# A change to a kernel

A Trainium2 kernel in raw Bass. Each change is traced through the code before it is run; then its result is given, and at the end why.

## The inputs

From the reference program:

~~~python
D_MODEL = 1024
BATCH = 1
SEQ = 256
DEPTH = 2
MLA_HEADS = 6
MLA_Q_RANK = 384
MLA_KV_RANK = 256
MLA_NOPE = 64
MLA_ROPE = 32
MLA_QK = MLA_NOPE + MLA_ROPE
MLA_V = 64
DIFF_HEADS = 4
DIFF_QK = 64
DIFF_V = 2 * DIFF_QK
GQA_HEADS = 6
GQA_KV_HEADS = 2
GQA_GROUP = GQA_HEADS // GQA_KV_HEADS
GQA_DIM = 64
GRID_W = 64
Q_BLOCK = 128
ROPE_THETA = 10000.0
EPS = 1e-6
FFN_HIDDEN = -(-(8 * D_MODEL) // (3 * 256)) * 256
IN_SIZES = [
    MLA_Q_RANK, MLA_KV_RANK, MLA_ROPE,
    DIFF_HEADS * 2 * DIFF_QK, DIFF_HEADS * 2 * DIFF_QK, DIFF_HEADS * DIFF_V,
    GQA_HEADS * GQA_DIM, GQA_KV_HEADS * GQA_DIM, GQA_KV_HEADS * GQA_DIM,
]
IN_WIDTH = sum(IN_SIZES)
IN_OFFSETS = [int(v) for v in np.cumsum(IN_SIZES)[:-1]]
MIX_WIDTH = MLA_HEADS * MLA_V + DIFF_HEADS * DIFF_V + GQA_HEADS * GQA_DIM
HEAD_DIM = 64
NA_HEADS = 8
NA_WIDTH = NA_HEADS * HEAD_DIM
NA_KH_MAX = 8
NA_KW = 16
NA_QCOLS = 16
NA_KCOLS = NA_QCOLS + NA_KW
SW_HEADS = 8
SW_KV_HEADS = 2
SW_WINDOW = 128
def setup_inputs(seed=0):
    out = dict(first_inputs(seed))
    for name, value in second_inputs(seed + 1).items():
        if name != "x":
            out[name + "_2"] = value
    return out
def setup_inputs(seed=0):
    import zlib
    import numpy as np
    out = dict(_drawn_inputs(seed))
    spreads = {}
    factors = {'mla_q_norm': 8.0,
     'mla_kv_norm': 8.0,
     'mla_q_gain': 8.0,
     'mla_k_gain': 8.0,
     'diff_q_gain': 4.109,
     'diff_k_gain': 3.832,
     'diff_out_gain': 4.325,
     'gqa_q_gain': 8.0,
     'gqa_k_gain': 8.0,
     'ffn_norm': 3.022,
     'emb_ln_g_2': 7.748,
     'emb_ln_b_2': 7.743,
     'b_gate_2': 34.288,
     'na_rpb_2': 8.0,
     'sw_sink_2': 64.0}
    for name, (base, spread) in spreads.items():
        noise = np.random.default_rng([zlib.crc32(name.encode()), seed]).standard_normal(out[name].shape)
        drawn = base * np.exp(spread * noise) if base else spread * noise
        out[name] = __import__('jax').numpy.asarray(drawn.astype(out[name].dtype))
    for name, factor in factors.items():
        out[name] = (out[name] * factor).astype(out[name].dtype)
    return out
~~~

## The kernel

This version passes the check below. Parts that the changes do not touch are left out, as marked.

~~~python
import math
from contextlib import ExitStack
import numpy as np
import concourse.bass as bass
from concourse import mybir
F32 = mybir.dt.float32
F32R = mybir.dt.float32r
I32 = mybir.dt.int32
U32 = mybir.dt.uint32
ALU = mybir.AluOpType
ACT = mybir.ActivationFunctionType
AX = mybir.AxisListType
P = 128
S = 256
TB = S // P
D = 1024
# ... lines 17 to 23 stand in the diff
MH, MQR, MKVR, MNOPE, MROPE, MV = 6, 384, 256, 64, 32, 64
MQK = MNOPE + MROPE
DH, DQ = 4, 64
DV = 2 * DQ
GH, GKV, GD = 6, 2, 64
C_CQ, C_CKV = 0, MQR
C_KR = C_CKV + MKVR
C_DQ = C_KR + MROPE
C_DK = C_DQ + 2 * DH * DQ
C_GQ = C_DK + 2 * DH * DQ
C_GK = C_GQ + GH * GD
C_GV = C_GK + GKV * GD
C_DV = C_GV + GKV * GD
W_IN1 = C_DV + DH * DV
MIX = MH * MV + DH * DV + GH * GD
O_ORDER = [3, 4, 5, 6, 0, 1, 2, 7, 8, 9]
FF1 = 2816
HD = 64
NH, SH, SKV = 8, 8, 2
W_NA = NH * HD
W_QKV2 = 3 * W_NA + SH * HD + 2 * SKV * HD
C_QS = 3 * W_NA
C_KS = C_QS + SH * HD
C_VS = C_KS + SKV * HD
ROT = HD // 4
# ... lines 49 to 60 left out
def chunks_in1():
    return [(C_CQ, MQR), (C_CKV, MKVR + MROPE), (C_DQ, 2 * DH * DQ), (C_DK, 2 * DH * DQ), (C_DV, DH * DV),
# ... lines 63 to 80 left out
TOTAL = MOE_AT + NE * H_EXP
assert 2 * H_EXP % PERIOD == 0 and MOE_AT % 2 == 0 and TOTAL % 2 == 0
SOURCES = LAYERS * (4 + 8) + 4
LEAD = AHEAD
def mixer2_at(l):
    return LAYERS * H_L1 + l * (H_MIX2 + H_FF1)
def stream_order():
    order = list(range(TOTAL))
    late = sum(halves_of(w) for _, w in chunks_in1()[4:])
    for l in range(LAYERS):
        a = l * H_L1 + H_IN1 - late
        b = l * H_L1 + H_IN1 + H_UQ + H_UKV
        n = H_UQ + H_UKV
        order[a:b] = list(range(b - H_UKV, b)) + list(range(b - n, b - H_UKV)) + list(range(a, b - n))
        order[b:b + H_O] = [b + k for k in O_ORDER]
    for l in range(LAYERS):
        a = mixer2_at(l)
        order[a:a + 12] = list(range(a + 8, a + 12)) + list(range(a, a + 8))
    for x in range(1, NE):
        a = MOE_AT + x * H_EXP
        order[a - 2:a + 4] = [a, a + 1, a + 2, a + 3, a - 2, a - 1]
    return order
A_H = 0
A_QA = A_H + TB * W_IN1
A_KV = A_QA + TB * MH * MQK
# ... lines 106 to 112 stand in the diff
B_H = 0
B_G = B_H + TB * W_H2
B_SS = B_G + TB * 2 * D
JUNK = TB * W_QKV2
N_QK2 = NH + SH // 2 + SKV
assert N_QK2 <= N_QK
N_MAP1 = 2 * DH + GH + MH
N_MAP2 = NH + SH
B_BT = B_SS + 2 * TB * S
NBT = 5
N_RS = 84
B_T = B_BT + NBT * TB * S
assert JUNK + TB * D <= B_SS
E_SIL = 0
E_HH = E_SIL + TB * FC
E_S = E_HH + TB * FC
E_XT = JUNK + TB * D
ROPEW = 2 * (MQK + DQ + GD)
F_MQ, F_MK, F_DQ, F_DK, F_GQ, F_GK = 0, MQK, 2 * MQK, 2 * MQK + DQ, 2 * MQK + 2 * DQ, 2 * MQK + 2 * DQ + GD
R_G, R_GS, R_OG, R_LAM = 0, ROPEW, 2 * ROPEW, 2 * ROPEW + DV
ROWV = R_LAM + 4 * DQ
CG_ATTN, CG_FFN, CG_Q, CG_KV = 0, KD, 2 * KD, 2 * KD + MQR // P
CGW = CG_KV + MKVR // P
def pool_halves():
    own = set()
# ... lines 138 to 160 left out
def wait(e, sem, value):
    if not isinstance(value, int) or value > 0:
        e.wait_ge(sem, value)
class Stream:
    def __init__(self):
        self.s, self.periods = 0, 0
    def half(self, d=0):
        s = self.s + d
        return s, self.periods
    def done(self, d=0):
        return self.periods * PERIOD + (self.s + d + 1)
def build(nc, A):
    ctx = ExitStack()
    with ctx:
        def sb(name, shape, dt=F32):
            return ctx.enter_context(nc.sbuf_tensor(name, shape, dt))
        def sem(name):
            return ctx.enter_context(nc.semaphore(name))
        raw = sb("raw", [P, RAW, HALF])
        w_hi = sb("w_hi", [P, SPLIT, HALF], F32R)
        w_lo = sb("w_lo", [P, SPLIT, HALF], F32R)
        X = sb("X", [P, TB, D])
        KX = MIX // P
        x_hi = sb("x_hi", [P, KX, S], F32R)
        x_lo = sb("x_lo", [P, KX, S], F32R)
        O = sb("O", [P, TB, MIX])
        arena_at = nc.sbuf_base
        arena = sb("arena", [P, max(A_END, B_T)])
        halves_at = nc.alloc_sbuf_tensor_at("tokens", [P, 2, TB, D], F32R, offset=arena_at + 4 * E_XT)
# ... lines 190 to 196 stand in the diff
        ident = sb("ident", [P, P])
        colg = sb("colg", [P, LAYERS, CGW])
        bcol = sb("bcol", [P, N_GATE])
        rw = sb("rw", [P, KD, 2 * NE], F32R)
        flag = sb("flag", [P, 8], I32)
        idx = sb("idx", [P, TB, 8], U32)
        bank = [ctx.enter_context(nc.psum_tensor(f"bank{i}", [P, 512], F32)) for i in range(8)]
        XS = O[:, :, 0:D]
        H = arena[:, A_H:A_QA].rearrange("p (t n) -> p t n", t=TB)
        QA = arena[:, A_QA:A_KV].rearrange("p (t n) -> p t n", t=TB)
        KV = arena[:, A_KV:A_KA].rearrange("p (t n) -> p t n", t=TB)
        KA = arena[:, A_KA:A_MLA].rearrange("p (t n) -> p t n", t=TB)
        H2 = arena[:, B_H:B_G].rearrange("p (t n) -> p t n", t=TB)
        GT = arena[:, B_G:B_SS].rearrange("p (b n) -> p b n", n=S)
        SS = arena[:, B_SS:B_BT].rearrange("p (b t n) -> p b t n", b=2, t=TB)
        BT = arena[:, B_BT:B_T].rearrange("p (b t n) -> p b t n", b=NBT, t=TB)
        OT_hi, OT_lo = qk_t[:, 0:2 * N_NA, :], qk_l[:, 0:2 * N_NA, :]
        junk = arena[:, JUNK:JUNK + TB * D].rearrange("p (t n) -> p t n", t=TB)
        SIL = arena[:, E_SIL:E_HH].rearrange("p (t n) -> p t n", t=TB)
        HH = arena[:, E_HH:E_S].rearrange("p (t n) -> p t n", t=TB)
        SE = arena[:, E_S:E_S + TB * P].rearrange("p (t n) -> p t n", t=TB)
        YE_hi = qk_t[:, 0:D // S, :].rearrange("p b n -> p (b n)")
        YE_lo = qk_t[:, D // S:2 * D // S, :].rearrange("p b n -> p (b n)")
        SET = qk_t[:, 2 * D // S:2 * D // S + 4, :]
        XT = [halves_at[:, i, :, :] for i in range(2)]
        SE2 = picks_at[:, :, :]
        x_sets = [(x_hi, x_lo), (qk_l[:, 0:KD, :], qk_l[:, KD:2 * KD, :])]
        sum_bank = [bank[1], bank[3], bank[6], bank[7]]
        CT = tab[:, 0:TB * ROPEW].rearrange("p (t n) -> p t n", t=TB)
# ... lines 226 to 236 stand in the diff
            at[0] += n
            assert at[0] <= SMALL
            return small[:, at[0] - n:at[0]]
# ... lines 240 to 246 stand in the diff
        sx, negmu, msx, rsx = sm(4), sm(2), sm(2), sm(2)
        rotc, rots = sm(TB * ROT), sm(TB * ROT)
        lg, m8, ixf = sm(16), sm(16), sm(16)
        dv, ev, w0, w1 = sm(2), sm(2), sm(2), sm(2)
        CW, POS = sm(2 * XW), sm(2 * XW)
        MSK = sm(16)
        oh0, oh1, tmp8 = sm(16), sm(16), sm(16)
        cntm = sm(8)
        cw_in, cw_slot, cw_pair = sm(4), sm(4), sm(4)
        og_col = sm(1)
        eps_c = sm(1)
        kr1, kr2 = sm(TB * MROPE), sm(TB * MROPE)
        iota8 = sm(8)
        iota = sb("iota", [P, S])
        tri, ones = tab[:, 2 * D:2 * D + P], tab[:, 2 * D + P:2 * D + 2 * P]
        router = sb("router", [P, KD, NE])
        raw_in = [sem(f"raw_in{i}") for i in range(RAW)]
        hi_done = sem("hi_done")
        lo_done = sem("lo_done")
        lo_pool = sem("lo_pool")
        w_used = sem("w_used")
        c_in = sem("c_in")
        x_in, first_in = sem("x_in"), sem("first_in")
        tab_in = sem("tab_in")
# ... lines 271 to 277 left out
        dve_step = sem("dve_step")
# ... lines 279 to 296 left out
        s_full = sem("s_full")
        mx_done = sem("mx_done")
        p_ready = sem("p_ready")
        pt_full = sem("pt_full")
# ... lines 301 to 341 left out
        def split_hi(e, st, d):
# ... lines 343 to 345 left out
            wait(e, w_used, st.done(d) - SPLIT)
# ... lines 347 to 398 left out
        def tp_stage(E, src, blocks, k0, gain=None, parts=1, banks=(4, 5, 6, 7), between=None):
            e = E.e
            E.pairs = (blocks + 1) // 2
            for b0 in range(0, blocks, 2):
# ... lines 403 to 406 left out
                if E.kind == "pe":
                    wait(e, tp_lo, E.tp.at(1 - len(banks)))
                    for b in range(nb):
                        for tb in range(TB):
                            i = e.transpose(pb[:, b * S + tb * P:b * S + (tb + 1) * P],
                                            src[:, tb, (b0 + b) * P:(b0 + b + 1) * P], ident[:, :])
# ... lines 413 to 446 left out
        def need_rs(E, n=None):
# ... lines 448 to 453 left out
        def row_scale(E, eps):
            if E.kind == "pool":
                e = E.e
                e.wait_ge(sq_done, E.xr.at(1))
                e.tensor_scalar(msx, ssx, 1.0 / D, eps, ALU.mult, ALU.add).then_inc(msx_done, 1)
# ... lines 459 to 463 left out
        def norm_transposes(E, gain, banks, first=False):
# ... lines 465 to 467 left out
        def gemm_cols(E, width, evac_act, evac_dve, fresh=False, aside=None, kn=KD, b=None):
# ... lines 469 to 474 left out
            if E.kind == "pe":
                wait(e, acc_act, E.acc.at(1 - 2))
                wait(e, acc_dve, E.acc.at(1 - 2))
# ... lines 478 to 500 left out
        def gemm_rows(E, nh, k0, b0=0):
# ... lines 502 to 513 left out
        def scalar_rows(E, fn, b0=0):
# ... lines 515 to 521 left out
        def over_heads(tab4, n):
            return tab4.unsqueeze(2).to_broadcast([P, TB, n, tab4.shape[2]])
        def scales(at, n, d):
            return rs[:, at:at + TB * n].rearrange("p (t h) -> p t h", t=TB).unsqueeze(3).to_broadcast([P, TB, n, d])
# ... lines 526 to 534 left out
        def sums(E, at, n, d, y):
            E.link(E.e.tensor_reduce(ms[:, at:at + TB * n], y.rearrange("p (m d) -> p m d", d=d), AX.X, ALU.add))
        def mean(E, at, n, d, whole):
            a, b = (1.0, EPS * d) if whole else (1.0 / d, EPS)
            return E.e.tensor_scalar(ms[:, at:at + n], ms[:, at:at + n], a, b, ALU.mult, ALU.add)
# ... lines 540 to 552 left out
        def unit(E, bk, dst, srcs, w=P, scale=1.0, gains=None, lag=1):
# ... lines 554 to 558 left out
            if E.kind == "pe":
                wait(e, qk_lo, E.qk.at(1 - lag))
                for b, src in enumerate(srcs):
                    for tb in range(TB):
                        i = e.transpose(pb[:, b * S + tb * P:b * S + (tb + 1) * P], src(tb), ident[:, :])
# ... lines 564 to 583 left out
                E.b2 = E.qk.at()
        def attention(E, maps, aside, act_copies=False, units=None, lag=1):
            e = E.e
            M = len(maps)
            O_BANK = bank[3]
            def by_act(m):
                return act_copies or m % 2 == 0
            def copied(m):
                n = sum(by_act(j) == by_act(m) for j in range(m + 1))
                return (pt_act, E.pa.at(n)) if by_act(m) else (pt_dve, E.pd.at(n))
            def copy(m):
                g = E.map.at(m)
                e.wait_ge(pt_full, g + 1)
                wait(e, o_full, g + 1 - 2)
                src = bank[2][:, :].rearrange("p (k n) -> p k n", k=TB)
                if E.kind == "act":
                    nc.scalar.copy(PT[:, m % 2, :, :], src).then_inc(pt_act, 1)
                else:
                    e.tensor_copy(PT[:, m % 2, :, :], src).then_inc(pt_dve, 1)
            values = E.acc.at()
            for step in range(M + lag + 1):
                m = step - lag
                if 0 <= m < M and E.kind == "act" and by_act(m):
                    copy(m)
                m = step
# ... lines 609 to 615 stand in the diff
                        for x in two:
                            e.wait_ge(qk_lo, x["ready"]())
                        if m == 0:
                            wait(e, acc_dve, values)
                        wait(e, mx_done, g if pair == 0 else g - 1)
                        for tb in range(TB):
                            t = slice(tb * P, (tb + 1) * P)
                            for part in range(3):
                                for n, x in enumerate(two):
                                    (qb, q0, q1), (kb, k0, k1) = x["q"], x["k"]
                                    q = (qk_l if part == 2 else qk_t)[q0:q1, qb, t]
                                    k = (qk_l if part == 1 else qk_t)[k0:k1, kb, :]
                                    i = e.matmul(bank[(m + n) % 2][:, tb * S:(tb + 1) * S], q, k,
# ... lines 629 to 651 stand in the diff
                m = step - lag
                if 0 <= m < M:
                    g = E.map.at(m)
                    tbk = bank[2]
                    if E.kind == "pe":
                        e.wait_ge(p_ready, g + 1)
                        if m:
                            e.wait_ge(*copied(m - 1))
                        wait(e, qk_lo, E.b2)
# ... lines 661 to 667 stand in the diff
                m = step - lag - 1
                if 0 <= m < M:
                    a = maps[m]
# ... lines 671 to 677 stand in the diff
                            wait(e, acc_dve, values)
                        e.wait_ge(*copied(m))
                        wait(e, o_done, g)
                        for tb in range(TB):
                            for kb in range(TB):
                                i = e.matmul(ob[:, tb * w:(tb + 1) * w], PT[:, m % 2, kb, tb * P:(tb + 1) * P],
                                             a["v"](kb), start=kb == 0, stop=kb == TB - 1)
                        i.then_inc(o_full, 1)
                    if E.kind == "dve":
                        e.wait_ge(p_ready, g + 1)
                        E.link(e.reciprocal(rsum[:, sc2], psum_[:, sc2]))
                        if a.get("minus"):
                            E.link(e.tensor_scalar(rsum[:, sc2], rsum[:, sc2], nlam[:, 0:1], None, ALU.mult))
                        e.wait_ge(o_full, g + 1)
                        src = ob[:, 0:TB * w].rearrange("p (t n) -> p t n", t=TB)
# ... lines 693 to 699 stand in the diff
                            i = e.tensor_tensor(a["out"], src, r, ALU.mult)
                        i.then_inc(o_done, 1)
                if units and not units(step, True):
                    units(step)
                aside(step)
                if units and units(step, True):
                    if E.kind == "pe" and step < M + lag:
                        e.wait_ge(*copied(step - lag))
                    units(step)
            E.pa.n += sum(by_act(m) for m in range(M))
            E.pd.n += sum(not by_act(m) for m in range(M))
            E.map.n += M
        def paired_attention(E, maps, aside, pairs_before):
            e = E.e
            M = len(maps)
            def copied(m):
                return (pt_act, E.pa.at(m // 2 + 1)) if m % 2 == 0 else (pt_dve, E.pd.at(m // 2 + 1))
            def copy(m):
                e.wait_ge(pt_full, E.map.at(m) + 1)
                wait(e, ot_full, pairs_before + m // 2)
                src = bank[2][:, :].rearrange("p (k n) -> p k n", k=TB)
                if E.kind == "act":
                    nc.scalar.copy(PT[:, m % 2, :, :], src).then_inc(pt_act, 1)
                else:
                    e.tensor_copy(PT[:, m % 2, :, :], src).then_inc(pt_dve, 1)
            def scores(two, m):
                for i, a in enumerate(two):
                    e.wait_ge(a.get("made", qk_lo), a["ready"]())
                wait(e, mx_done, E.map.at(m))
                for tb in range(TB):
                    t = slice(tb * P, (tb + 1) * P)
                    for step in range(3):
                        for i, a in enumerate(two):
                            (qb, q0, q1), (kb, k0, k1) = a["q"], a["k"]
                            q = (qk_l if step == 2 else qk_t)[q0:q1, qb, t]
                            k = (qk_l if step == 1 else qk_t)[k0:k1, kb, :]
                            x = e.matmul(bank[i][:, tb * S:(tb + 1) * S], q, k, start=step == 0, stop=step == 2)
                            if tb == TB - 1 and step == 2:
                                x.then_inc(s_full, 1)
            for step in range(M + 2):
# ... lines 740 to 742 left out
                if m < M:
                    a = maps[m]
                    g = E.map.at(m)
                    sc2 = slice(2 * (m % 4), 2 * (m % 4) + 2)
                    if E.kind == "pe" and m % 2 == 0:
                        scores(maps[m:m + 2], m)
                    if E.kind == "dve":
                        e.wait_ge(s_full, g + 1)
                        a["bias_wait"](E)
                        wait(e, p_ready, g + 1 - 2)
                        for tb in range(TB):
                            i = e.tensor_tensor_reduce(SS[:, m % 2, tb, :], bank[m % 2][:, tb * S:(tb + 1) * S],
                                                       a["bias"][:, tb, :], -1.0, a.get("nsink", 3.0e38),
                                                       ALU.add, ALU.min,
                                                       negm[:, 2 * (m % 4) + tb:2 * (m % 4) + tb + 1])
                        i.then_inc(mx_done, 1)
                    if E.kind == "act":
                        e.wait_ge(mx_done, g + 1)
                        wait(e, pt_full, g + 1 - 2)
                        if "sink" in a:
                            nc.scalar.activation(esink[:, sc2], negm[:, sc2], ACT.Exp, bias=a["sink"], scale=1.0)
                        for tb in range(TB):
                            j = 2 * (m % 4) + tb
                            i = nc.scalar.activation(PP[:, m % 2, tb, :], SS[:, m % 2, tb, :], ACT.Exp,
                                                     bias=negm[:, j:j + 1], scale=-1.0,
                                                     accum_out=psum_[:, j:j + 1])
                        i.then_inc(p_ready, 1)
                    if E.kind == "dve":
# ... lines 771 to 773 left out
                        if "sink" in a:
                            E.link(e.tensor_tensor(psum_[:, sc2], psum_[:, sc2], esink[:, sc2], ALU.add))
                        E.link(e.reciprocal(rsum[:, sc2], psum_[:, sc2]))
                        for tb in range(TB):
                            j = 2 * (m % 4) + tb
                            i = e.tensor_scalar(PP[:, m % 2, tb, :], PP[:, m % 2, tb, :], rsum[:, j:j + 1], None,
# ... lines 780 to 782 left out
                if 0 <= m < M:
                    if E.kind == "pe":
# ... lines 785 to 787 left out
                        for kb in range(TB):
                            for tb in range(TB):
                                i = e.transpose(bank[2][:, kb * S + tb * P:kb * S + (tb + 1) * P],
                                                PP[:, m % 2, tb, kb * P:(kb + 1) * P], ident[:, :])
                        i.then_inc(pt_full, 1)
                    if E.kind == "dve" and m == M - 1:
                        copy(m)
                if step >= 3 and step % 2 == 1:
# ... lines 796 to 798 left out
                    if E.kind == "pe":
                        e.wait_ge(*copied(2 * p))
                        e.wait_ge(*copied(2 * p + 1))
                        wait(e, ot_lo, n - 2)
                        for kb in range(TB):
                            for c in range(2):
                                i = e.matmul(bank[3][c * HD:(c + 1) * HD, half], maps[2 * p + c]["v"](kb),
                                             PT[:, c, kb, :], start=kb == 0, stop=kb == TB - 1)
# ... lines 807 to 818 left out
        def add_to_x(E, alpha, banks):
            e = E.e
            if E.kind == "dve":
                for c in range(2):
                    for tb in range(TB):
                        x = X[:, tb, c * 512:(c + 1) * 512]
                        i = e.scalar_tensor_tensor(x, x, alpha, banks[2 * tb + c][:, :], ALU.mult, ALU.add)
# ... lines 826 to 831 left out
        def first_layer(E, l):
# ... lines 833 to 855 left out
            def rotate(part, c, f, at):
# ... lines 857 to 868 left out
                if part == 1 and c == C_DQ:
                    rows_made["diff"] = E.rs.at()
                    if E.kind == "dve":
                        E.link(crossed(E, x, 8, f, [(0, DQ)], z, 0))
                        E.link(e.tensor_tensor(x, x, over_heads(CT[:, :, f:f + DQ], 8), ALU.mult))
                        e.tensor_tensor(x, x, z, ALU.add).then_inc(qk_src, 1)
                    E.qks.n += 1
                if part == 1 and c == C_DK and E.kind == "dve":
                    E.link(turned(E, x, 8, f, [(0, DQ)], heads_view(t1, 8, 64), z, 0))
                    E.link(e.tensor_tensor(t1, t1, t2, ALU.add))
# ... lines 879 to 883 left out
            def latent_squares(part):
                if part == 0:
# ... lines 886 to 889 left out
                    if E.kind == "act":
                        e.wait_ge(hs_src, E.hs.at())
                        for j, (c, n) in enumerate(((C_CQ, MQR), (C_CKV, MKVR))):
# ... lines 893 to 898 left out
                if part == 1:
                    if E.kind == "dve":
                        e.wait_ge(hs_done, E.hs.at())
                        e.tensor_scalar(ms[:, at_l:at_l + 4], ms[:, at_l:at_l + 4], 1.0, EPS, ALU.mult,
                                        ALU.add).then_inc(ms_ready, 1)
# ... lines 904 to 922 left out
            def gain_column():
                if E.kind == "pe":
                    e.wait_ge(tab_in, (l + 1) * 48)
                    e.wait_ge(qk_lo, E.qk.at())
                    e.transpose(bank[0][:, 0:P], rowv[:, R_OG:R_OG + DV], ident[:, :]).then_inc(og_full, 1)
# ... lines 928 to 941 left out
            def latent_rows(kn, n, b0, tiles, dst, j, aside):
                if E.kind == "act":
                    need_rs(E, rows_made["latent"])
                if E.kind == "pe":
                    e.wait_ge(qk_lo, E.qk.at())
                    if b0 == 4:
                        wait(e, acc_act, E.acc.at(-1))
                        wait(e, acc_dve, E.acc.at(-1))
# ... lines 950 to 997 left out
            def tables(part):
                if E.kind == "dve" and part == 0:
                    e.wait_ge(tab_in, (l + 1) * 48)
                if E.kind == "dve" and part < 2:
                    ta, g = ((CT, R_G), (ST, R_GS))[part]
                    e.tensor_tensor(ta, ta, rowv[:, g:g + ROPEW].unsqueeze(1).to_broadcast([P, TB, ROPEW]), ALU.mult)
                if E.kind == "dve" and part == 2:
                    for j in range(2):
                        a = R_LAM + 2 * j * DQ
                        i = e.tensor_tensor_reduce(t1[:, 0:DQ], rowv[:, a:a + DQ], rowv[:, a + DQ:a + 2 * DQ], 1.0, 0.0,
                                                   ALU.mult, ALU.add, lamv[:, j:j + 1])
                        E.link(i)
                    e.engine_nop().then_inc(lam_sum, 1)
                if E.kind == "act" and part == 2:
                    e.wait_ge(lam_sum, l + 1)
                    nc.scalar.activation(lame[:, :], lamv[:, :], ACT.Exp).then_inc(lam_exp, 1)
                if E.kind == "dve" and part == 3:
                    e.wait_ge(lam_exp, l + 1)
                    E.link(e.tensor_tensor(nlam[:, :], lame[:, 1:2], lame[:, 0:1], ALU.subtract))
                    E.link(e.tensor_scalar(nlam[:, :], nlam[:, :], -lambda_init, None, ALU.add))
# ... lines 1018 to 1037 left out
            def latent_heads(step):
# ... lines 1039 to 1046 left out
                ksq = arena[:, A_KA:A_KA + TB * MH * MNOPE]
# ... lines 1048 to 1050 left out
                if step == 1:
                    if E.kind == "dve":
# ... lines 1053 to 1055 left out
                        for tb in range(TB):
                            E.link(e.tensor_tensor_reduce(z[:, 0:MROPE], kr[:, tb, 0], kr[:, tb, 0], 1.0, 0.0,
                                                          ALU.mult, ALU.add, ssk[:, tb:tb + 1]))
                        m = ms[:, at_mk:at_mk + nq_].rearrange("p (t h) -> p t h", t=TB)
                        E.link(e.tensor_tensor(m, m, ssk.unsqueeze(2).to_broadcast([P, TB, MH]), ALU.add))
# ... lines 1061 to 1065 left out
                if step == 2 and E.kind == "dve":
# ... lines 1067 to 1069 left out
                    E.link(e.tensor_tensor(q4[:, :, :, MNOPE:MQK], q4[:, :, :, MNOPE:MQK], zq, ALU.add))
                if step == 3 and E.kind == "dve":
# ... lines 1072 to 1076 left out
                    E.link(e.tensor_tensor(kr1, kr1, kr2, ALU.add))
                if step == 4 and E.kind == "dve":
                    need_rs(E, rows_made["mla"])
                    e.tensor_tensor(k4[:, :, :, 0:MNOPE], heads_view(yk, MH, MNOPE), scales(at_mk, MH, MNOPE), ALU.mult)
                    kb = kr1.rearrange("p (t h d) -> p t h d", t=TB, h=1)
                    for tb in range(TB):
                        r = rs[:, at_mk + tb * MH:at_mk + (tb + 1) * MH].unsqueeze(2).to_broadcast([P, MH, MROPE])
                        i = e.tensor_tensor(k4[:, tb, :, MNOPE:MQK], kb[:, tb].to_broadcast([P, MH, MROPE]), r,
# ... lines 1085 to 1089 left out
            def grouped(part, c, h, f, at):
# ... lines 1091 to 1103 left out
                if part == 1 and c == C_GQ:
                    rows_made["gqa"] = E.rs.at()
                    if E.kind == "dve":
                        E.link(crossed(E, x, h, f, turns, z, 0))
                        E.link(e.tensor_tensor(x, x, over_heads(CT[:, :, f:f + GD], h), ALU.mult))
                        e.tensor_tensor(x, x, z, ALU.add).then_inc(qk_src, 1)
                        drain_dve(E)
                    E.qks.n += 1
                if part == 1 and c == C_GK and E.kind == "dve":
                    E.link(turned(E, x, h, f, turns, heads_view(y, h, GD), z, 0))
                    E.link(e.tensor_tensor(heads_view(y, h, GD), heads_view(y, h, GD), z, ALU.add))
# ... lines 1115 to 1120 left out
            def diff_norm(h0, part):
                n = DH // 2
                at = at_d + h0 * TB
                a = MH * MV + h0 * DV
                x3 = O[:, :, a:a + n * DV]
                x = x3.rearrange("p t (h d) -> p t h d", h=n)
                y = sc_mla[:, 0:TB * n * DV]
# ... lines 1128 to 1130 left out
                if part == 1:
                    if E.kind == "dve":
                        e.wait_ge(hs_done, E.hs.at())
                        sums(E, at, n, DV, y)
                        mean(E, at, TB * n, DV, False).then_inc(ms_ready, 1)
                    rsqrt(E, at, TB * n)
                if part == 2:
                    if E.kind == "dve":
                        need_rs(E)
                        e.tensor_tensor(x, x, scales(at, n, DV), ALU.mult).then_inc(qk_src, 1)
# ... lines 1141 to 1212 left out
                    unit(E, 4 + step % 2, pair_of(b_gq + j), [blk(H, C_GQ + (j + i) * P) for i in range(2)], lag=2)
                    ready[MH] = E.qk.at()
                if step == 13:
                    if E.kind == "pe":
                        e.wait_ge(qk_src, made["diff23"])
                    out_unit(7, 5, 2, 2 * DH, scale=og_col[:, 0:1], lag=2)
                if step == 15:
                    out_unit(2, 0, 2, 2 * DH + 4)
                if step == 17:
                    out_unit(2, 2, 1, 2 * DH + 6)
                if step == 19:
                    out_unit(2, 7, 1, 2 * DH + 9)
                if step == 21:
                    out_unit(2, 8, 1, 2 * DH + 11)
            gq, gkv = column_halves(5, 4), column_halves(6, 6)
            def fill(step):
                if step in (0, 2, 4, 6, 7):
                    if step == 0 and E.kind == "pe":
                        wait(e, acc_act, E.acc.at())
                        wait(e, acc_dve, E.acc.at())
                    next(gq, None)
                if step in (8, 9, 10):
                    if step == 8 and E.kind == "pe":
                        e.wait_ge(qk_lo, ready[1])
# ... lines 1237 to 1244 stand in the diff
                        grouped(0, C_GQ, GH, F_GQ, at_g)
                    else:
                        diff_norm(0, step - 6)
                if step == 9:
                    grouped(1, C_GQ, GH, F_GQ, at_g)
                    made["gq"] = E.qks.at()
                    diff_norm(0, 2)
                    made["diff01"] = E.qks.at()
                if step in (10, 11):
                    diff_norm(DH // 2, step - 10)
                if step == 11:
                    grouped(0, C_GK, GKV, F_GK, at_g + TB * GH)
                if step == 12:
                    diff_norm(DH // 2, 2)
                    made["diff23"] = E.qks.at()
                    grouped(1, C_GK, GKV, F_GK, at_g + TB * GH)
                    grouped(2, C_GK, GKV, F_GK, at_g + TB * GH)
                    made["gk"] = E.qks.at()
            def rows(at, n):
                return nrs[:, at:at + n + 1:n]
            def first(h, at, n):
                return dict(norms=slice(at, at + n)) if h == 0 else {}
            maps = []
            for h in range(DH):
                for c in range(2):
                    o = MH * MV + h * DV
                    maps.append(dict(pair=c, **first(2 * h + c, at_q, 2 * TB * DH),
                                     q=(h, c * 64, c * 64 + 64), k=(DH + h, c * 64, c * 64 + 64),
                                     rows=rows(at_q + 2 * h + c, 2 * DH), rows_made=lambda: rows_made["diff"],
                                     width=DV, minus=c == 1, ready=lambda h=h: diff_ready[h // 2],
                                     v=lambda kb, h=h: H[:, kb, C_DV + h * DV:C_DV + (h + 1) * DV],
                                     out=O[:, :, o:o + DV]))
            for h in range(MH):
                maps.append(dict(**first(h, at_m, TB * MH), q=(place(2 * h), 0, MQK), k=(place(2 * h + 1), 0, MQK), rows=rows(at_m + h, MH), rows_made=lambda: rows_made["mla"], width=MV,
                                 ready=lambda h=h: ready[h],
                                 v=lambda kb, h=h: KV[:, kb, h * P + MNOPE:(h + 1) * P],
                                 out=O[:, :, h * MV:(h + 1) * MV]))
            for i in range(GH):
                kv = i % GKV
                h = kv * gg + i // GKV
                maps.append(dict(pair=kv, **first(i, at_g, TB * GH), q=(b_gq + h % gg, kv * 64, kv * 64 + 64), k=(b_gq + gg, kv * 64, kv * 64 + 64),
                                 rows=rows(at_g + 2 * (h % gg) + kv, GH), rows_made=lambda: rows_made["gqa"],
                                 width=GD, ready=lambda: ready[MH],
                                 v=lambda kb, kv=kv: H[:, kb, C_GV + kv * GD:C_GV + (kv + 1) * GD],
                                 out=O[:, :, MH * MV + DH * DV + h * GD:MH * MV + DH * DV + (h + 1) * GD]))
            attention(E, maps, fill, act_copies=True, units=units, lag=2)
# ... lines 1291 to 1307 left out
        def ffn(E, nc_, tbs, t0=0, hook=None, scaled=False, chain=0, enter=None):
# ... lines 1309 to 1319 left out
            def gu_half(hx, fresh=False, t0=t0, b0=0, free=False, xs=(x_hi, x_lo)):
# ... lines 1321 to 1329 left out
                if E.kind == "pe" and hx == 0 and not free:
                    wait(e, h_ready, E.ff.at())
# ... lines 1332 to 1334 left out
            def turn(step=None, hook=hook, hT=(hT_hi, hT_lo)):
# ... lines 1336 to 1342 left out
                if E.kind == "pe":
                    e.wait_ge(h_ready, n)
                    for f in range(2):
                        for tb in range(tbs):
                            i = e.transpose(tr[f][:, tb * P:(tb + 1) * P], HH[:, tb, f * P:(f + 1) * P], ident[:, :])
# ... lines 1348 to 1532 left out
        def ln_add(E, tb, alpha, banks, landed=None):
            e = E.e
            if E.kind == "dve":
                for c in range(2):
# ... lines 1537 to 1539 left out
                    i = e.scalar_tensor_tensor(x, x, alpha, banks[2 * tb + c][:, :], ALU.mult, ALU.add,
                                               accum_out=sx[:, 2 * tb + c:2 * tb + c + 1])
                E.link(i)
                E.link(e.tensor_tensor(negmu[:, tb:tb + 1], sx[:, 2 * tb:2 * tb + 1], sx[:, 2 * tb + 1:2 * tb + 2],
                                       ALU.add))
# ... lines 1545 to 1560 left out
        def ln_mid(E, tb):
            e = E.e
            if E.kind == "dve":
                e.wait_ge(lnb_in, E.ln.at(1) * 16)
                e.wait_ge(mu_ready, TB * E.ln.at() + tb + 1)
                E.link(e.scalar_tensor_tensor(XS[:, tb, :], X[:, tb, :], negmu[:, tb:tb + 1], GB[:, 0:D],
                                              ALU.add, ALU.mult))
        def ln_last(E, tb):
            e = E.e
            if E.kind == "dve":
                e.wait_ge(ln_rs, TB * E.ln.at() + tb + 1)
                for c in range(2):
                    w = slice(c * 512, (c + 1) * 512)
                    e.scalar_tensor_tensor(X[:, tb, w], XS[:, tb, w], rsx[:, tb:tb + 1],
                                           GB[:, D + c * 512:D + (c + 1) * 512], ALU.mult, ALU.add).then_inc(
                                               tp_src, 1)
        def tb_blocks(E, tb, banks):
            e = E.e
            t = slice(tb * P, (tb + 1) * P)
            for u in range(2):
# ... lines 1581 to 1583 left out
                if E.kind == "pe":
                    e.wait_ge(tp_src, E.src.at(2 * tb + u + 1))
                    for b in range(4):
                        k = 4 * u + b
                        i = e.transpose(pb[:, b * P:(b + 1) * P], X[:, tb, k * P:(k + 1) * P], ident[:, :])
# ... lines 1589 to 1596 left out
        def crossing(E, alpha, tail, part, routed=False):
# ... lines 1598 to 1661 left out
        def second_mixer(E, l, enter):
# ... lines 1663 to 1759 left out
            def bias_columns():
                if E.kind == "pe":
                    e.wait_ge(gb_in, (l + 1) * 16)
                    e.transpose(bank[4][:, 0:N_GATE], GT[0:N_GATE, N_GATE - 3, 0:P],
                                ident[0:N_GATE, 0:N_GATE]).then_inc(bc_full, 1)
# ... lines 1765 to 1767 left out
            def rotary():
                if E.kind == "dve":
# ... lines 1770 to 1773 left out
                    for tb in range(TB):
                        x = H2[:, tb, a:a + n * HD].rearrange("p (h d) -> p h d", h=n)[:, :, 0:ROT]
                        c = rotc[:, tb * ROT:(tb + 1) * ROT].unsqueeze(1).to_broadcast([P, n, ROT])
# ... lines 1777 to 1780 left out
                        for i0, i1 in ((0, h), (h, 0)):
                            i = e.tensor_tensor(z[:, :, i0:i0 + h], x[:, :, i1:i1 + h],
                                                rots[:, tb * ROT + i0:tb * ROT + i0 + h].unsqueeze(1).to_broadcast(
                                                    [P, n, h]), ALU.mult)
                        E.link(i)
                        E.link(e.tensor_tensor(x, y, z, ALU.add))
                    k0 = W_NA + SH * HD
                    for tb in range(TB):
                        x = H2[:, tb, k0:k0 + SKV * HD].rearrange("p (k d) -> p k d", k=SKV).unsqueeze(2)
                        i = e.tensor_copy(GT[:, KS2 + tb, :].rearrange("p (k c d) -> p k c d", k=SKV, c=2),
                                          x.to_broadcast([P, SKV, 2, HD]))
# ... lines 1792 to 1831 left out
            def gated(j):
# ... lines 1833 to 1835 left out
                if E.kind == "dve":
# ... lines 1837 to 1842 left out
                    e.tensor_tensor(z, z, g, ALU.add).then_inc(yg_src, 1)
# ... lines 1844 to 1880 left out
            def next_half():
# ... lines 1882 to 1886 left out
                if E.kind == "pe":
                    e.wait_ge(bc_done, l + 1)
                    wait(e, acc_act, E.acc.at())
                    wait(e, acc_dve, E.acc.at())
# ... lines 1891 to 1895 left out
                for c in range(4):
                    if E.kind == "pe":
                        e.wait_ge(qk_lo, E.qk.at())
                        wait(e, gate_raw, n_gate + 4 * c - 4)
# ... lines 1900 to 1922 left out
            maps = []
            for h in range(NH):
# ... lines 1925 to 1928 left out
                maps.append(dict(q=(j, p0, p0 + 64), k=(N_NA + j, p0, p0 + 64),
                                 bias=BT[:, h % (NBT - 1)], bias_wait=bias_wait,
                                 v=lambda kb, h=h: H2[:, kb, h * HD:(h + 1) * HD],
                                 made=proj_lo, ready=lambda: n_proj + N_NA))
            for h in range(SH):
                kv, c = h // sg, h % 2 * HD
                maps.append(dict(q=(NH + h // 2, c, c + HD), k=(NH + SH // 2 + kv, c, c + HD),
                                 bias=BT[:, NBT - 1], bias_wait=lambda E: None,
                                 sink=sinkb[:, h:h + 1], nsink=nsinkb[:, h:h + 1],
                                 v=lambda kb, kv=kv: H2[:, kb, W_H2 - P + kv * HD:W_H2 - P + (kv + 1) * HD],
# ... lines 1939 to 1942 left out
            paired_attention(E, maps, fill, n_pair)
# ... lines 1944 to 1983 left out
        def moe(E, enter):
# ... lines 1985 to 1991 left out
            if E.kind == "dve":
                e.wait_ge(lg_full, 1)
                E.link(e.tensor_reduce(lg.rearrange("p (t n) -> p t n", t=TB), bank[0][:, 0:4 * NE].rearrange(
                    "p (t a n) -> p t n a", t=TB, a=2), AX.X, ALU.add))
# ... lines 1996 to 2004 left out
                io = iota8.unsqueeze(1).to_broadcast([P, TB, 8])
                v3 = lambda a: a.rearrange("p (t n) -> p t n", t=TB)
                e.tensor_tensor(v3(oh0), io, x3[:, :, 0:1].to_broadcast([P, TB, 8]), ALU.is_equal)
                e.tensor_tensor(v3(oh1), io, x3[:, :, 1:2].to_broadcast([P, TB, 8]), ALU.is_equal)
                e.tensor_tensor(dv.unsqueeze(2), m3[:, :, 1:2], m3[:, :, 0:1], ALU.subtract).then_inc(top_done, 1)
                e.wait_ge(exp_done, 1)
                E.link(e.tensor_scalar(w1, ev, 1.0, None, ALU.add))
# ... lines 2012 to 2016 left out
                e.tensor_tensor(cw3, v3(oh0), w0.unsqueeze(2).to_broadcast([P, TB, 8]), ALU.mult)
                E.link(e.tensor_tensor(v3(tmp8), v3(oh1), w1.unsqueeze(2).to_broadcast([P, TB, 8]), ALU.mult))
                E.link(e.tensor_tensor(cw3, cw3, v3(tmp8), ALU.add))
                e.tensor_tensor(MSK, oh0, oh1, ALU.add).then_inc(route, 1)
            if E.kind == "act":
                e.wait_ge(top_done, 1)
                nc.scalar.activation(ev, dv, ACT.Exp).then_inc(exp_done, 1)
# ... lines 2024 to 2031 left out
            if E.kind == "dve":
                e.wait_ge(pos_full, 1)
                E.link(e.tensor_scalar(ps3, bank[2][:, 0:16].rearrange("p (t n) -> p t n", t=TB), 1.0, None, ALU.add))
                E.link(e.tensor_tensor(ps3, ps3, v3(MSK), ALU.mult))
                E.link(e.tensor_scalar(ps3, ps3, -1.0, None, ALU.add))
# ... lines 2037 to 2079 left out
        def pair_piece(E, p, q):
# ... lines 2081 to 2096 left out
            if j < 2:
                if E.kind == "pe":
                    for tb in range(TB):
                        i = e.transpose(out[:, tb * P:(tb + 1) * P], SE2[:, tb, j * P:(j + 1) * P].bitcast(F32),
                                        ident[:, :])
# ... lines 2102 to 2114 left out
        def gather_piece(E, p, buf, out=bank[2][:, 2 * P:4 * P], si=None):
# ... lines 2116 to 2119 left out
            if E.kind == "pe":
# ... lines 2121 to 2125 left out
                for j in range(2):
# ... lines 2127 to 2132 left out
                    else:
                        i = e.transpose(o, SE[:, j, :], ident[:, :])
# ... lines 2135 to 2144 left out
        def scatter(E, buf, first=False, last=False):
# ... lines 2146 to 2228 left out
        def program(E):
# ... lines 2230 to 2232 left out
            if E.kind == "dve":
# ... lines 2234 to 2236 left out
                e.memset(zero, 0.0)
# ... lines 2238 to 2261 left out
        def pool_tables(E, l):
            if E.kind == "pool":
# ... lines 2264 to 2266 left out
                e.dma_start(rowv, A["rowv"][l:l + 1, :].to_broadcast([P, ROWV])).then_inc(tab_in, 16)
        def pool_ln(E, n):
            if E.kind == "pool":
# ... lines 2270 to 2275 left out
                e.dma_start(GB, A["lngb"][n:n + 1, :].to_broadcast([P, 2 * D])).then_inc(lnb_in, 16)
        def pool_mixer(E, l):
# ... lines 2278 to 2284 left out
            e.dma_start(sinkb, A["sink"][l:l + 1, :].to_broadcast([P, SH])).then_inc(bg_in, 16)
# ... lines 2286 to 2289 left out
        def pool_bias(E, l, step):
            h = step + NBT - 2
            if E.kind == "pool" and NBT - 1 <= h < NH:
                E.e.wait_ge(mx_done, E.map.at(step))
# ... lines 2294 to 2300 left out
        def _(sp):
            sp.dma_start(X[:, :, :], A["x"].rearrange("(t p) n -> p t n", p=P)).then_inc(x_in, 16)
            sp.dma_start(ident[:, :], A["ident"]).then_inc(first_in, 16)
# ... lines 2304 to 2394 left out
def _layout(a):
# ... lines 2396 to 2398 left out
    for l in range(LAYERS):
        w = f("w_in")[l]
        v = C_GQ
        w = np.concatenate([w[:, :v], w[:, v + DH * DV:], w[:, v:v + DH * DV]], 1)
# ... lines 2403 to 2432 left out
    one, zero = np.ones((S, MNOPE), np.float32), np.zeros((S, MNOPE), np.float32)
    mc, msn = [one, cm, cm], [zero, -snm, snm]
# ... lines 2435 to 2455 left out
    out["ident"] = np.eye(P, dtype=np.float32)
# ... lines 2457 to 2472 left out
~~~

## The check

Each version is built for the chip and then run in the instruction-level simulator with its race detector on. The run must end, and the outputs must be finite and agree with the reference within bounds. A version can fail by a data race, a semaphore race, a deadlock, NaN or inf, wrong values, a read of memory that it has not written, or a refusal by the build. The simulator fills memory that was never written with NaN and refuses most reads of bytes that still belong to an earlier tile.

## Change 1, to the kernel above

~~~diff
--- before.py
+++ after.py
@@ -17,7 +17,7 @@
 KD = D // P
 LAYERS = 2
 EPS = 1e-6
-SMALL = 864
+SMALL = 884
 XW = 12
 LN_EPS = 1e-5
 ALPHA = (2 * LAYERS) ** 0.25
@@ -106,7 +106,7 @@
 A_KA = A_KV + TB * MH * (MNOPE + MV)
 A_MLA = A_KA + TB * MH * MQK
 A_T3 = A_MLA + TB * MH * (MQK + MROPE)
-A_END = A_T3 + TB * DV
+A_END = A_T3
 N_QK1 = 2 * DH + GH // GKV + 1
 N_QK = N_QK1 + 2 * MH - 2 * DH
 W_H2 = W_QKV2 - 2 * W_NA
@@ -190,7 +190,7 @@
         picks_at = nc.alloc_sbuf_tensor_at("picks", [P, TB, 2 * P], F32R, offset=arena_at + 4 * (E_S + TB * P))
         qk_t = sb("qk_t", [P, N_QK, S], F32R)
         qk_l = sb("qk_l", [P, N_QK, S], F32R)
-        PP = sb("PP", [P, 2, TB, S])
+        PP = sb("PP", [P, 4, TB, S])
         PT = sb("PT", [P, 2, TB, S])
         tab = sb("tab", [P, 2 * TB * ROPEW + ROWV])
         small = sb("small", [P, SMALL])
@@ -226,11 +226,10 @@
         ST = tab[:, TB * ROPEW:2 * TB * ROPEW].rearrange("p (t n) -> p t n", t=TB)
         rowv = tab[:, 2 * TB * ROPEW:]
         GB = tab[:, 0:2 * D]
-        BG = PP[:, :, :, :].rearrange("p b t n -> p (b t n)")
+        BG = PP[:, 0:2, :, :].rearrange("p b t n -> p (b t n)")
         BG2 = PT[:, :, :, :].rearrange("p b t n -> p (b t n)")
         t1, t2 = BG, BG2
         sc_mla = arena[:, A_MLA:A_T3]
-        t3 = arena[:, A_T3:A_END]
         hT_hi, hT_lo = x_hi[:, KD:KD + 2, :], x_lo[:, KD:KD + 2, :]
         at = [0]
         def sm(n):
@@ -240,7 +239,7 @@
         half_c = sm(64)
         ms, rs = sm(N_RS), sm(N_RS)
         ssx, ssk = sm(2), sm(2)
-        mx, negm, psum_, rsum, esink = sm(8), sm(8), sm(8), sm(8), sm(8)
+        negm, psum_, rsum, esink = sm(16), sm(16), sm(16), sm(8)
         lamv, lame, nlam = sm(2), sm(2), sm(1)
         sinkb, nsinkb = sm(8), sm(8)
         zero, nrs = sm(1), sm(N_RS)
@@ -609,7 +608,7 @@
                 if m < M:
                     a = maps[m]
                     g = E.map.at(m)
-                    sc2 = slice(2 * (m % 4), 2 * (m % 4) + 2)
+                    sc2 = slice(2 * (m % 8), 2 * (m % 8) + 2)
                     pair = a.get("pair")
                     if E.kind == "pe" and pair != 1:
                         two = maps[m:m + 2] if pair == 0 else [a]
@@ -629,23 +628,25 @@
                                                  start=part == 0, stop=part == 2)
                                     if tb == TB - 1 and part == 2:
                                         i.then_inc(s_full, 1)
-                    if E.kind == "dve":
+                    if E.kind == "dve" and pair != 1:
                         if "norms" in a:
                             need_rs(E, a["rows_made"]())
                             E.link(e.tensor_scalar(nrs[:, a["norms"]], rs[:, a["norms"]], -1.0, None, ALU.mult))
-                        e.wait_ge(s_full, g + 1)
-                        wait(e, pt_full, g + 1 - 2)
-                        for tb in range(TB):
-                            j = 2 * (m % 4) + tb
-                            i = e.tensor_tensor_reduce(PP[:, m % 2, tb, :], bank[m % 2][:, tb * S:(tb + 1) * S],
-                                                       zero.to_broadcast([P, S]), a["rows"][:, tb:tb + 1], 3.0e38,
-                                                       ALU.add, ALU.min, negm[:, j:j + 1])
-                        i.then_inc(mx_done, 1)
+                        for n, x in enumerate(maps[m:m + 2] if pair == 0 else [a]):
+                            e.wait_ge(s_full, g + n + 1)
+                            wait(e, pt_full, g + n + 1 - 4)
+                            for tb in range(TB):
+                                j = 2 * ((m + n) % 8) + tb
+                                i = e.tensor_tensor_reduce(PP[:, (m + n) % 4, tb, :],
+                                                           bank[(m + n) % 2][:, tb * S:(tb + 1) * S],
+                                                           zero.to_broadcast([P, S]), x["rows"][:, tb:tb + 1], 3.0e38,
+                                                           ALU.add, ALU.min, negm[:, j:j + 1])
+                            i.then_inc(mx_done, 1)
                     if E.kind == "act":
                         e.wait_ge(mx_done, g + 1)
                         for tb in range(TB):
-                            j = 2 * (m % 4) + tb
-                            i = nc.scalar.activation(PP[:, m % 2, tb, :], PP[:, m % 2, tb, :], ACT.Exp,
+                            j = 2 * (m % 8) + tb
+                            i = nc.scalar.activation(PP[:, m % 4, tb, :], PP[:, m % 4, tb, :], ACT.Exp,
                                                      bias=negm[:, j:j + 1], scale=-1.0,
                                                      accum_out=psum_[:, j:j + 1])
                         i.then_inc(p_ready, 1)
@@ -661,7 +662,7 @@
                         for kb in range(TB):
                             for tb in range(TB):
                                 i = e.transpose(tbk[:, kb * S + tb * P:kb * S + (tb + 1) * P],
-                                                PP[:, m % 2, tb, kb * P:(kb + 1) * P], ident[:, :])
+                                                PP[:, m % 4, tb, kb * P:(kb + 1) * P], ident[:, :])
                         i.then_inc(pt_full, 1)
                     if E.kind == "dve" and not by_act(m):
                         copy(m)
@@ -671,7 +672,7 @@
                     g = E.map.at(m)
                     w = a["width"]
                     ob = O_BANK
-                    sc2 = slice(2 * (m % 4), 2 * (m % 4) + 2)
+                    sc2 = slice(2 * (m % 8), 2 * (m % 8) + 2)
                     if E.kind == "pe":
                         if m == 0:
                             wait(e, acc_act, values)
@@ -693,7 +694,7 @@
                         r = rsum[:, sc2].unsqueeze(2).to_broadcast([P, TB, w])
                         if a.get("minus"):
                             for tb in range(TB):
-                                j = 2 * (m % 4) + tb
+                                j = 2 * (m % 8) + tb
                                 i = e.scalar_tensor_tensor(a["out"][:, tb], src[:, tb], rsum[:, j:j + 1],
                                                            a["out"][:, tb], ALU.mult, ALU.add)
                         else:
@@ -1237,8 +1238,10 @@
                     next(gkv, None)
                 if step >= 14:
                     out_half(step - 14)
-                if step < 5:
-                    latent_heads(step)
+                if step == 0:
+                    latent_heads(0)
+                if 2 <= step < 6:
+                    latent_heads(step - 1)
                     made["mla"] = E.qks.at()
                 if step in (6, 7, 8):
                     if step == 8:
~~~

### Trace

1. The diff, in order:
- `SMALL` goes from 864 to 884.
- `A_END` drops the 256-float `t3` tail, and the `t3` view goes.
- `PP` grows from 2 to 4 slots. `BG` and `t1` stay on slots 0 and 1.
- `mx` is deleted. `negm`, `psum_` and `rsum` become 16 wide; `esink` stays 8.
- In `attention`, the column pairs use `m % 8` and the PP slots use `m % 4`.
- DVE handles both maps of a pair at its first step, skips `pair == 1`, and waits on `pt_full` four maps back instead of two.
- `latent_heads(1..4)` moves from steps 1..4 to steps 2..5. `made["mla"]` is set at steps 2..5.

2. Does `small` still fit? The `sm` calls add up as follows:
- 64+168+4 = 236, then 48+8 gives 292, 5 gives 297, 16 gives 313, 85 gives 398 and 10 gives 408.
- 64 gives 472, 48 gives 520, 8 gives 528, 48 gives 576, 16 gives 592, 48 gives 640 and 8 gives 648.
- 12 gives 660, 2 gives 662, 128 gives 790 and 8 gives 798.

798 is below 884, so `assert at[0] <= SMALL` holds.

3. Does the shorter arena cut off a view?
- `W_IN1` = 2848, so `A_QA` = 5696, `A_KV` = 6848, `A_KA` = 8384, `A_MLA` = 9536 and `A_T3` = 11072.
- `B_T` = 7680 + 2560 = 10240, so the arena is now 11072 floats.
- `tokens` starts at `E_XT` = 4608 + 2048 = 6656 and spans 4096 floats, ending at 10752.
- `sc_mla` ends exactly at 11072.

All of these are inside. No printed line names `t3` or `mx` apart from the deleted ones.

4. SBUF space. `PP` adds 4096 bytes, `small` adds 80 and the arena gives back 1024, a net growth of 3152 bytes per partition. The tensors whose sizes are printed are:
- X 8192, `x_hi` and `x_lo` 20480, O 10240, arena 44288;
- qk pair 32768, PP 8192, PT 4096, tab 12288, small 3536;
- ident 512, colg 168, iota 1024, and under 1 KiB for `rw`, `flag`, `idx` and `router`.

That is about 146.6 thousand bytes of the about 208 KiB usable by the Trainium skill's SBUF page, leaving about 66200. `raw`, `w_hi`, `w_lo` and `bcol` have sizes set on omitted lines (`RAW`, `SPLIT`, `HALF`, `N_GATE`), so the total cannot be formed. This remains a residual risk of refusal.

5. PP slot reuse. M = 8 + 6 + 6 = 20.
- At m=0 (pair 0), DVE writes slots 0 and 1. Its waits are `g+n+1-4` = -3 and -2, which are skipped.
- At m=2 it writes slots 2 and 3, with waits of -1 and 0.
- At m=4 it writes slot 0 after `pt_full >= 1`, which is map 0's transpose, and slot 1 after `pt_full >= 2`, which is map 1's. These are the right readers.
- At m=8 (single) it writes slot 0 after `pt_full >= 5`, which is map 4's transpose.
- At m=14 it writes slots 2 and 3 after counts 11 and 12, maps 10 and 11.
- At m=18 it writes slots 2 and 3 after counts 15 and 16, maps 14 and 15.

In layer 1 the base is 20 and 20 % 4 = 0. Slot 0 waits for count 17, which is map 16, its last user. The count and the slot agree everywhere.

6. Do the wider waits deadlock?
- At m=4, DVE needs `s_full` 5 and 6. PE issues both scores in its step 4, after `wait(e, mx_done, g)` with g=4. DVE reached that count at m=2.
- DVE also needs `pt_full >= 2`. PE transposes map 1 at step 3 (lag 2), before its step 4. That needs `p_ready` 2, which ACT gives in its step 1 after `mx_done >= 2`, reached in DVE step 0.
- ACT at step 4 first runs `copy(2)`, which needs PE's step-4 transpose. That transpose follows the scores and needs only ACT step 2.
- At m=9 (single), PE waits for `mx_done >= 8`, and DVE does not depend on PE's later work.

At the end, step 19 is skipped by DVE while ACT takes `mx_done` 20 from step 18. No cycle appears in the printed lines.

7. Score banks. A pair writes banks 0 and 1 only after every earlier maximum. A single map m waits for count `g - 1`, so map m-2, the previous user of bank `m % 2`, has been read. DVE reads `bank[(m + n) % 2]`, matching PE. The PSUM page's bank rule is kept, because `mx_done` sits on the last read of the bank. `s_full` is raised for n=0 and then n=1, and the Trainium skill's TensorE page has matmuls complete in program order.

8. Was the move from 4 to 8 column pairs sufficient? At step m, DVE writes `negm` for map m+1, and ACT may then write `psum_` for it. The column's earlier user is map m-7. DVE read its `psum_` at step m-4, since `m = step - lag - 1`, before the maximum of step m raised `mx_done`. With four pairs the earlier user would be m-3, read in step m after that maximum, so the widening is needed and is present.

ACT's reading of `negm` for map m-7 precedes its `p_ready`, hence its `pt_full`, which DVE's wait at `g - 2` covers. The next call restarts at column 0, last used by map 16. By then DVE has waited on `o_full` of every map. `paired_attention` uses only columns 0..7 and PP slots 0 and 1, still inside the tensors.

9. Can `norms` be lost on a skipped `pair == 1` map? `first(...)` gives it at index 0 only: map 0 (pair 0), map 8 (single) and map 14 (`kv` = 0, so pair 0). Each block covers its partner's rows: 16 columns for diff and 12 for gqa. `x["rows"]` takes the correct map, and the negation still goes through `E.link` before it is read.

10. The moved `latent_heads`. Calls run 0 at step 0, 1 at step 2, 2 at step 3, 3 at step 4 and 4 at step 5, so the order is kept. The other `fill` work that raises `hs`, `rs` or `qks` begins at step 6, so the counters keep their order. The row scales for map 8 come from part 1 or so, well before step 8.

Could `diff_norm(0, 0)` at step 6 overwrite `sc_mla` while part 4 reads `yk`? Its input includes map 3's output, which DVE finishes in step 6, after `fill(5)` on the same in-order queue. The exact wait is left out.

11. Does a consumer take `made["mla"]` too early? The lines of `units` for the MLA heads are left out. Map 8 needs `ready[0]` at step 8, and `fill(8)` waits for `ready[1]` before using bank 6, so both units come by step 7. A unit at step 5 placed before `fill(5)` would take the step-4 value and could read K before part 4 wrote it. A unit at step 6 or 7, or at step 5 after the fill, is correct. No printed line shows the early case.

12. Does `t1`, still on PP slots 0 and 1, collide? In layer 1, DVE scratch writes follow DVE's waits on `o_full` for all 20 maps, which come after every PE transpose of PP. No printed scratch name reaches slots 2 and 3.

13. Weighing. The riskiest new access is DVE's early write of the second map's PP slot and `negm` column. It is closed by `wait(e, pt_full, g + n + 1 - 4)` with 4 slots and 8 column pairs. What remains is unseen: the SBUF total, and the step of the first MLA unit against `made["mla"]`. The forecast is a pass, with a data race from the unit step as the leading alternative.

Verdict before the run: it passes the check (chance of passing: 77 in 100).

### Result

The version passed the check. It also gave the right result on a Trainium2 chip.

## Why change 1 passed

A near version failed with a data race:

~~~text
RaceCondition: Single-core race (core 0)
WRITE(small) without proper synchronization with prior op READ(small) which is DVE instruction #129, but this WRITE is only synchronized with DVE instructions through #128.
Prior Instruction I-23887 : DVE Reciprocal wait:S[p_ready]>=2 out=[dt.float32@small_set+262:[[864, 128], [1, 2]]] in=[dt.float32@small_set+254:[[864, 128], [1, 2]]]  update:S[dve_step]++1
[cut]
~~~

From that version to this one:

~~~diff
--- before.py
+++ after.py
@@ -18,5 +18,5 @@
 LAYERS = 2
 EPS = 1e-6
-SMALL = 864
+SMALL = 884
 XW = 12
 LN_EPS = 1e-5
@@ -240,5 +240,5 @@
         ms, rs = sm(N_RS), sm(N_RS)
         ssx, ssk = sm(2), sm(2)
-        mx, negm, psum_, rsum, esink = sm(8), sm(8), sm(8), sm(8), sm(8)
+        negm, psum_, rsum, esink = sm(16), sm(16), sm(16), sm(8)
         lamv, lame, nlam = sm(2), sm(2), sm(1)
         sinkb, nsinkb = sm(8), sm(8)
@@ -609,5 +609,5 @@
                     a = maps[m]
                     g = E.map.at(m)
-                    sc2 = slice(2 * (m % 4), 2 * (m % 4) + 2)
+                    sc2 = slice(2 * (m % 8), 2 * (m % 8) + 2)
                     pair = a.get("pair")
                     if E.kind == "pe" and pair != 1:
@@ -637,5 +637,5 @@
                             wait(e, pt_full, g + n + 1 - 4)
                             for tb in range(TB):
-                                j = 2 * ((m + n) % 4) + tb
+                                j = 2 * ((m + n) % 8) + tb
                                 i = e.tensor_tensor_reduce(PP[:, (m + n) % 4, tb, :],
                                                            bank[(m + n) % 2][:, tb * S:(tb + 1) * S],
@@ -646,5 +646,5 @@
                         e.wait_ge(mx_done, g + 1)
                         for tb in range(TB):
-                            j = 2 * (m % 4) + tb
+                            j = 2 * (m % 8) + tb
                             i = nc.scalar.activation(PP[:, m % 4, tb, :], PP[:, m % 4, tb, :], ACT.Exp,
                                                      bias=negm[:, j:j + 1], scale=-1.0,
@@ -673,5 +673,5 @@
                     w = a["width"]
                     ob = O_BANK
-                    sc2 = slice(2 * (m % 4), 2 * (m % 4) + 2)
+                    sc2 = slice(2 * (m % 8), 2 * (m % 8) + 2)
                     if E.kind == "pe":
                         if m == 0:
@@ -695,5 +695,5 @@
                         if a.get("minus"):
                             for tb in range(TB):
-                                j = 2 * (m % 4) + tb
+                                j = 2 * (m % 8) + tb
                                 i = e.scalar_tensor_tensor(a["out"][:, tb], src[:, tb], rsum[:, j:j + 1],
                                                            a["out"][:, tb], ALU.mult, ALU.add)
~~~

DVE now writes the maxima of both maps of a pair at the pair's first step. This raises `mx_done` for map m+1 one step early, so ACT may overwrite `psum_` one step early too.

In the near version, with `m % 4`, step 4 raises `mx_done` to 6 for map 5. Only then does the same step, in its `m = step - lag - 1` part, run `e.reciprocal(rsum[:, sc2], psum_[:, sc2])` for map 1. ACT's exponential of map 5 needs `mx_done` 6 and writes the same pair through `accum_out=psum_[:, j:j + 1]`.

The message fits. With `psum_` at 252, `small_set+254` is pair 1, and `wait:S[p_ready]>=2` is map 1. The write is ordered only through #128, and the reciprocal is #129. #128 fits the last maximum of map 5, the instruction just before that reciprocal in the printed code. The writer is not named, but in the printed `attention` only ACT's exponential writes `psum_`, and the next map after map 1 on pair 1 is map 5.

With `m % 8` and 16 columns, map m+1 shares a pair with map m-7, whose reciprocal DVE ran at step m-4, before that `mx_done`. In the kernel before the change, map 5's maximum came at step 5, after map 1's reciprocal.

The deciding rule comes from the code and the message: a semaphore raised by an earlier instruction orders nothing issued after it. The version was also right on a chip; the near version on a chip is not run.

The trace in hindsight. The forecast was right. Step 8 decided it: with four pairs the earlier user is m-3, "read in step m after that maximum", which is the near version's race.

Step 6 has a false detail: the transpose of map 2 "needs only ACT step 2". It also has `e.wait_ge(*copied(m - 1))`, ACT's copy of map 1 at its step 3, and `wait(e, qk_lo, E.b2)`. No cycle results.

Step 11's "both units come by step 7" is proved only for `ready[0]`; `units(8)` may run before `fill(8)`, so the second rests on left-out lines. Steps 4, 10, 11 and 12 leaned on omitted lines or guesses. The pass settles the space doubt and, for this build, the `made["mla"]` and `yk` doubts.

To carry over. When a producer's step is moved earlier so that its semaphore rises sooner, check every small per-map buffer the waiting engine then overwrites, and whether the last reader of that slot is issued before the raising instruction.
